# A change to a kernel

A Trainium2 kernel in Tile. Each change is traced through the code before it is run; then its result is given, and at the end why.

## The inputs

From the reference program:

~~~python
D_MODEL = 1024
BATCH = 1
SEQ = 256
DEPTH = 2
CTX_LEN = 256
GRID_W = 64
CONV_DIM = 512
CONV_K = 31
NA_HEADS = 8
HEAD_DIM = 64
NA_DIM = NA_HEADS * HEAD_DIM
NA_KH_MAX = 8
NA_KW = 16
ROPE_THETA = 10000.0
FFN_DIM = 2816
FFN_CONV_K = 3
N_BRANCH = 2
EPS = 1e-6
GLU_END = 2 * CONV_DIM
QKV_END = GLU_END + 3 * NA_DIM
IN_DIM = QKV_END + N_BRANCH * D_MODEL
N_MIXERS = 2
SB_HEADS = 16
SB_HEAD_DIM = D_MODEL // SB_HEADS
Q_BLOCK = 128
D_RNN = (D_MODEL * 5) // 4
LRU_BLOCKS = 10
LRU_BLOCK_W = D_RNN // LRU_BLOCKS
CONV_W = 4
LRU_C = 8.0
D_FF = ((8 * D_MODEL // 3 + 127) // 128) * 128
N_SUB = 3
MACARON_W = 0.5
N_SB_LAYERS = (DEPTH + 1) // 2
N_LRU_LAYERS = DEPTH // 2
_drawn_inputs = setup_inputs
def setup_inputs(seed=0):
    out = dict(first_inputs(seed))
    for name, value in second_inputs(seed + 1).items():
        if name != "x":
            out[name + "_2"] = value
    return out
def setup_inputs(seed=0):
    import zlib
    import numpy as np
    out = dict(_drawn_inputs(seed))
    spreads = {}
    factors = {'norm1_g': 8.0,
     'conv_dw_b': 6.096,
     'conv_ln_g': 8.0,
     'conv_ln_b': 8.0,
     'na_rpb': 8.0,
     'norm2_g': 5.443,
     'ffn_dw_b': 4.849,
     'lru_b_r_2': 7.524,
     'lru_b_i_2': 3.331,
     'final_norm_g_2': 2.803}
    for name, (base, spread) in spreads.items():
        noise = np.random.default_rng([zlib.crc32(name.encode()), seed]).standard_normal(out[name].shape)
        drawn = base * np.exp(spread * noise) if base else spread * noise
        out[name] = jnp.asarray(drawn.astype(out[name].dtype))
    for name, factor in factors.items():
        out[name] = (out[name] * factor).astype(out[name].dtype)
    return out
~~~

## The kernel

This version passes the check below. Parts that the changes do not touch are left out, as marked.

~~~python
import math
from contextlib import ExitStack
import numpy as np
import concourse.bass as bass
import concourse.tile as tile
from concourse import mybir
from concourse._compat import with_exitstack
F32 = mybir.dt.float32
F32R = mybir.dt.float32r
AF = mybir.ActivationFunctionType
ALU = mybir.AluOpType
AX = mybir.AxisListType
P = 128
D = 1024
T = 256
KD = 8
FFN = 2816
KF = 22
CK = 31
CPAD = 15
UW = T + 2 * CPAD
RNN = 1280
KR = 10
EPS = 1e-6
NEG = -1.0e30
N_HALVES = 562
FILL_NS = 15000
C_ID, C_ONE, C_R, C_U, C_TRI, C_COS, C_SIN = 0, 128, 256, 384, 512, 640, 896
NC_COLS = 1152
_VEC = [
# ... lines 31 to 38 left out
VO = {}
# ... lines 40 to 43 left out
NV_COLS = _o
class Weights:
    AHEAD_LOAD = 3
    AHEAD_SPLIT = 2
    def __init__(self, nc, pool_raw, pool_hl, dram):
        self.nc, self.pr, self.ph, self.dram = nc, pool_raw, pool_hl, dram
        self.pos = 0
        self.order = []
        self.raw = {}
        self.hl = {}
        self.n_load = 0
        self.n_split = 0
    def load_to(self, i):
        while self.n_load <= min(i, N_HALVES - 1):
            t = self.pr.tile([P, 1024], F32, tag="raw", name="raw")
            self.nc.sync.dma_start(out=t, in_=self.dram[self.n_load])
            self.raw[self.n_load] = t
            self.n_load += 1
    def split_to(self, i):
        while self.n_split <= min(i, N_HALVES - 1):
            self.load_to(self.n_split)
            r = self.raw.pop(self.n_split)
            h = self.ph.tile([P, 1024], F32R, tag="whi", name="whi")
            l = self.ph.tile([P, 1024], F32R, tag="wlo", name="wlo")
            self.nc.scalar.copy(h, r)
            self.nc.vector.tensor_tensor(l, r, h.bitcast(F32), op=ALU.subtract)
            self.hl[self.n_split] = (h, l)
            self.n_split += 1
            self.load_to(self.n_split + self.AHEAD_LOAD - 1)
    def block(self, key, r0, c0, n=1):
        half, o = divmod(self.pos, 8)
        assert o + n <= 8
        self.split_to(half + self.AHEAD_SPLIT)
        if o == 0:
            self.hl.pop(half - 1, None)
        h, l = self.hl[half]
        self.order.append((key, r0, c0, n))
        self.pos += n
        s = slice(o * P, (o + n) * P)
        return h[:, s], l[:, s]
@with_exitstack
def two_block_kernel(ctx: ExitStack, tc: tile.TileContext, order, xT_d, ctxT_d, wst, mv, vec_d, cst_d, rpb_d, wri_d, out_d):
    nc = tc.nc
    V, S, PE, G = nc.vector, nc.scalar, nc.tensor, nc.gpsimd
    one = ctx.enter_context(tc.tile_pool(name="one", bufs=1))
    praw = ctx.enter_context(tc.tile_pool(name="praw", bufs=4))
    phl = ctx.enter_context(tc.tile_pool(name="phl", bufs=3))
    pada = ctx.enter_context(tc.tile_pool(name="pada", bufs=4))
    ptmp = ctx.enter_context(tc.tile_pool(name="ptmp", bufs=8))
    pbig = ctx.enter_context(tc.tile_pool(name="pbig", bufs=2))
    psml = ctx.enter_context(tc.tile_pool(name="psml", bufs=6))
    pslot = ctx.enter_context(tc.tile_pool(name="pslot", bufs=1))
    pps = ctx.enter_context(tc.tile_pool(name="pps", bufs=6, space=bass.MemoryType.PSUM))
    cst = one.tile([P, NC_COLS], F32, name="cst")
    vec = one.tile([P, NV_COLS], F32, name="vec")
    xT = one.tile([P, KD, 2 * T], F32, name="xT")
    h_hi = one.tile([P, KD, 2 * T], F32R, name="h_hi")
    h_lo = one.tile([P, KD, 2 * T], F32R, name="h_lo")
    ssq = one.tile([P, 2 * T], F32, name="ssq")
    rstd = one.tile([P, 2 * T], F32, name="rstd")
    csil = one.tile([P, 24], F32, name="csil")
    crep = one.tile([P, 2, KD, 2, 16], F32, name="crep")
    mod = one.tile([P, 30 + 12, KD], F32, name="mod")
    eps_c = one.tile([P, 1], F32, name="eps_c")
    am = one.tile([P, 16, KD], F32, name="am")
    ident, ones = cst[:, C_ID:C_ID + P], cst[:, C_ONE:C_ONE + P]
    rmat, umat = cst[:, C_R:C_R + P], cst[:, C_U:C_U + P]
    cos_t, sin_t = cst[:, C_COS:C_COS + T], cst[:, C_SIN:C_SIN + T]
    def vcol(name, i, n=1):
        return vec[:, VO[name] + i:VO[name] + i + n]
    class Slots:
        def __init__(self, first, w, dt=F32):
            self.first, self.w, self.dt, self.t = first, w, dt, {}
        def __getitem__(self, i):
            per = 512 // self.w
            s = i // per
            if self.first + s >= 24:
                if not self.t:
                    self.t[0] = wide()
                return self.t[0][:, i * self.w:i * self.w + self.w]
            if s not in self.t:
                n = f"s{self.first + s}"
                self.t[s] = pslot.tile([P, 512], self.dt, tag=n, name=n)
            o = i % per * self.w
            return self.t[s][:, o:o + self.w]
    def wide():
        return pslot.tile([P, 2288], F32, tag="wide", name="wide")
    def tmp(w=512, dt=F32):
        return ptmp.tile([P, 512], dt, tag="tmp", name="tmp")[:, :w]
    def psum():
        return pps.tile([P, 512], F32, tag="ps", name="ps")
    W = Weights(nc, praw, phl, wst)
    order.append(W)
    mvq = []
    bg = []
    def pump(ns):
        while ns > 0 and bg:
            try:
                ns -= next(bg[0])
            except StopIteration:
                bg.pop(0)
    def finish(g):
        for _ in g:
            pass
        for lst in (bg, mvq):
            if g in lst:
                lst.remove(g)
    ada_loaded = {}
    ada_next = [2 * KD]
    def ada_first():
        for g in range(2):
            for k in range(KD):
                for h in range(2):
                    n = (g * KD + k) * 2 + h
                    if n < 24:
                        t = pslot.tile([P, 512], F32, tag=f"s{n}", name=f"s{n}")
                    elif n < 28:
                        if n == 24:
                            wd = wide()
                        t = wd[:, 512 * (n - 24):512 * (n - 23)]
                    else:
                        t = tmp()
                    nc.sync.dma_start(out=t, in_=mv[g, k, :, 512 * h:512 * h + 512])
                    ada_loaded[g * KD + k, h] = t
    def ada_load(n):
        while ada_next[0] < min(n, 30 * KD):
            g, k = divmod(ada_next[0], KD)
            t = pada.tile([P, 1024], F32, tag="ada", name="ada")
            nc.sync.dma_start(out=t, in_=mv[g, k])
            for h in range(2):
                ada_loaded[ada_next[0], h] = t[:, 512 * h:512 * h + 512]
            ada_next[0] += 1
    def matvec(g, cset, jobs):
        q = pps.tile([P, 512], F32, tag="mv", name="mv", bufs=1)
        for k in range(0, KD, 2):
            n = g * KD + k
            if g > 1:
                ada_load(n + 4)
            for e in range(2):
                for h in range(2):
                    r = 64 * h + 32 * e
                    PE.matmul(
                        q[r:r + 32, :], lhsT=crep[:, cset, k + e].rearrange("p a b -> p (a b)"),
                        rhs=ada_loaded.pop((n + e, h)), start=k == 0, stop=k == KD - 2,
                    )
            if g > 1:
                ada_load(n + 6)
            yield 900
        while fin:
            finalize()
        rows = pada.tile([P, 512], F32, tag="rows", name="rows", bufs=1)
        S.copy(rows, q)
        fin.append((g, rows, jobs))
    def finalize():
        g, rows, jobs = fin.pop(0)
        q = psum()
        for j in range(4):
            PE.transpose(q[:, j * P:j * P + P], rows[:, j * P:j * P + P], ident)
        qv = q.rearrange("p (j h e x) -> p h e j x", j=4, h=2, e=2)
        for v, slot, bcol in jobs:
            m = mod[:, slot, :].rearrange("p (h j) -> p h j", h=2)
            b = vec[:, bcol:bcol + KD].rearrange("p (h j) -> p h j", h=2)
            V.tensor_tensor(m, qv[:, :, 0, :, 16 * v], b, op=ALU.add)
            V.tensor_tensor(m, qv[:, :, 1, :, 16 * v], m, op=ALU.add)
    fin = []
    mv_tasks = {}
    for l in range(2):
        for j in range(6):
            jobs = [(0, l * 6 + j, VO["b_ada"] + 48 * l + 8 * j)]
            if l == 0 or j < 2:
                jobs.append((1, 30 + (j if l == 0 else 6 + j), VO["b_ada"] + 48 * l + 8 * j))
            mv_tasks[l * 6 + j] = matvec(l * 6 + j, 0, jobs)
    for l in range(2):
        for j in range(9):
            s = 12 + 9 * l + j
            mv_tasks[s] = matvec(s, 1, [(0, s, VO["mod_b"] + 72 * l + 8 * j)])
    def fill(steps):
        while steps > 0 and mvq:
            try:
                if next(mvq[0]):
                    steps -= 1
            except StopIteration:
                mvq.pop(0)
    hooks = []
    since = [0]
    def tick(pe_ns):
        if fin:
            finalize()
        if hooks:
            try:
                next(hooks[0])
            except StopIteration:
                hooks.pop(0)
        since[0] += pe_ns
        if since[0] > FILL_NS:
            since[0] -= FILL_NS
            fill(1)
    def drain_hooks():
        while hooks:
            tick(0)
    def need(*slots):
        for s in slots:
            finish(mv_tasks[s])
            while any(f[0] <= s for f in fin):
                finalize()
    def ss_add(k, t0, t1):
        x = xT[:, k, t0:t1]
        if k == 0:
            S.activation(ssq[:, t0:t1], x, AF.Square)
        else:
            q = tmp(t1 - t0)
            S.activation(q, x, AF.Square)
            V.tensor_tensor(ssq[:, t0:t1], ssq[:, t0:t1], q, op=ALU.add)
    def rsqrt(y, q, n, width):
        S.activation(y, q, AF.Abs_reciprocal_sqrt, scale=1.0 / width, bias=eps_c)
        v, t = tmp(n), tmp(n)
        V.tensor_scalar(v, q, -0.5 / width, -0.5 * EPS, op0=ALU.mult, op1=ALU.add)
        V.tensor_tensor(t, y, y, op=ALU.mult)
        V.tensor_tensor(t, t, v, op=ALU.mult)
        V.scalar_tensor_tensor(y, t, 1.5, y, op0=ALU.add, op1=ALU.mult)
    def rstd_of(t0, t1, steps=3):
        n = t1 - t0
        q = psum()
        PE.matmul(q[:, :n], lhsT=ones, rhs=ssq[:, t0:t1], start=True, stop=True)
        fill(steps)
        rsqrt(rstd[:, t0:t1], q[:, :n], n, D)
    lazy = []
    def norm_split(segs):
        def one_tile(k):
            for t0, t1, a, sh in segs:
                hp = tmp(t1 - t0)
                V.scalar_tensor_tensor(
                    hp, xT[:, k, t0:t1], a[:, k:k + 1], rstd[:, t0:t1], op0=ALU.mult, op1=ALU.mult
                )
                s = sh[:, k:k + 1]
                S.activation(h_hi[:, k, t0:t1], hp, AF.Identity, bias=s)
                V.scalar_tensor_tensor(
                    h_lo[:, k, t0:t1], hp, s, h_hi[:, k, t0:t1].bitcast(F32), op0=ALU.add, op1=ALU.subtract
                )
        assert not lazy
        lazy.extend((one_tile, k) for k in range(KD))
    def scaled(slot, sc, g):
        a = am[:, slot]
        V.scalar_tensor_tensor(a, sc, 1.0, g, op0=ALU.add, op1=ALU.mult)
        return a
    def mm3(q, wb, rh, rl, start, stop):
        wh, wl = wb
        PE.matmul(q, lhsT=wh, rhs=rh, start=start, stop=False)
        PE.matmul(q, lhsT=wh, rhs=rl, start=False, stop=False)
        PE.matmul(q, lhsT=wl, rhs=rh, start=False, stop=stop)
    def proj(key, cols, ks, rhs, n, evac, pump_ns, r0=0, group=1):
        i = 0
        while i < len(cols):
            part = cols[i:i + group]
            i += len(part)
            ns = len(part) * len(ks) * 3 * n * 0.425
            qs = [psum() for _ in part]
            for j, k in enumerate(ks):
                for _ in range(2 if j == 0 else 1):
                    if lazy:
                        f, kk = lazy.pop(0)
                        f(kk)
                for q, c in zip(qs, part):
                    rh, rl = rhs(k)
                    mm3(q[:, :n], W.block(key, r0 + k * P, c), rh, rl, j == 0, j == len(ks) - 1)
                if group > 1:
                    pump(pump_ns * group / len(ks))
            if group == 1:
                pump(pump_ns)
            for c, q in zip(part, qs):
                evac(c, q)
            tick(ns)
            group = 1
    def hrhs(t0, t1):
        return lambda k: (h_hi[:, k, t0:t1], h_lo[:, k, t0:t1])
    def split_out(hi, lo, src):
        S.copy(hi, src)
        V.tensor_tensor(lo, src, hi.bitcast(F32), op=ALU.subtract)
    def seg_view(ap, ns):
        return ap.rearrange("p (s t) -> p s t", s=ns)
    def mixer1(l, first_group):
# ... lines 325 to 327 left out
        key = ("w_in", l)
        upad = wide()[:, :4 * ns * UW].rearrange("p (i s t) -> p i s t", s=ns, t=UW)
        cacc = Slots(0, n_tok)
        qT, kT, vt = Slots(4, 512), Slots(8, 512), Slots(12, 512)
# ... lines 332 to 337 left out
        def glu_evac(c, q):
            if c < 512:
                pend[c] = q
                return
            sg = tmp(n_tok)
            S.activation(sg, q[:, :n_tok], AF.Sigmoid)
            i = (c - 512) // P
            V.tensor_tensor(
                upad[:, i, :, CPAD:CPAD + T], seg_view(pend.pop(c - 512)[:, :n_tok], ns), seg_view(sg, ns), op=ALU.mult
            )
        def conv_task():
            for i in range(4):
                acc = seg_view(cacc[i], ns)
                for t in range(CK):
                    w = vcol("conv_dw", (l * CK + t) * 4 + i)
                    src = upad[:, i, :, t:t + T]
                    if t == 0:
                        S.activation(acc, src, AF.Identity, scale=w, bias=vcol("conv_dw_b", l * 4 + i))
                    else:
                        V.scalar_tensor_tensor(acc, src, w, acc, op0=ALU.mult, op1=ALU.add)
                        yield n_tok * 1.04 + 130
        cols = [c for i in range(4) for c in (P * i, 512 + P * i)]
        proj(key, cols, range(KD), hrhs(0, n_tok), n_tok, glu_evac, 0, group=4 if first_group else 1)
        conv = conv_task()
        bg.insert(0, conv)
        def rope(dst):
            yield
            rp = psum()
            PE.matmul(rp[:, :T], lhsT=rmat, rhs=dst, start=True, stop=True)
            t1 = tmp(T)
            V.tensor_tensor(t1, rp[:, :T], sin_t, op=ALU.mult)
            t2 = tmp(T)
            V.tensor_tensor(t2, dst, cos_t, op=ALU.mult)
            V.tensor_tensor(dst, t1, t2, op=ALU.add)
        def q_evac(c, q):
            i = (c - 1024) // P
            S.activation(qT[i][:, :n_tok], q[:, :n_tok], AF.Copy, scale=0.125)
            hooks.append(rope(qT[i][:, :T]))
        def k_evac(c, q):
            i = (c - 1536) // P
            S.copy(kT[i], q)
            hooks.append(rope(kT[i][:, :T]))
        proj(key, [1024 + P * i for i in range(4)], range(KD), hrhs(0, n_tok), n_tok, q_evac, pz)
        proj(key, [1536 + P * i for i in range(4)], range(KD), hrhs(0, 2 * T), 2 * T, k_evac, pz)
        def v_half(half):
            qs = [psum() for _ in range(4)]
            for k in range(KD):
                wh, wl = W.block(key, k * P, 2048 + 256 * half, 2)
                for c in range(4):
                    tk = slice(P * c, P * c + P)
                    PE.matmul(qs[c][:, :T], lhsT=h_hi[:, k, tk], rhs=wh, start=k == 0, stop=False)
                    PE.matmul(qs[c][:, :T], lhsT=h_lo[:, k, tk], rhs=wh, start=False, stop=False)
                    PE.matmul(qs[c][:, :T], lhsT=h_hi[:, k, tk], rhs=wl, start=False, stop=k == KD - 1)
                pump(pz * 0.5)
                if k % 2:
                    tick(2600)
            for c in range(4):
                S.copy(vt[c][:, 256 * half:256 * half + 256], qs[c][:, :T])
        units = [(0, i, qc) for i in range(4) for qc in range(2)]
# ... lines 397 to 399 left out
        halves = [slice(0, 64), slice(64, P)]
        def stage_a(u):
            kind, i, qc = u
            tq = T * kind + P * qc
            qs = [psum() for _ in range(2)]
            for kc in ((0, 1) if kind == 0 else (1,)):
                o = kc * T if kind == 0 else 0
                for q, hp in zip(qs, halves):
                    PE.matmul(
                        q[:, o:o + T], lhsT=qT[i][hp, tq:tq + P], rhs=kT[i][hp, kc * T:kc * T + T], start=True, stop=True
                    )
            ss = []
            for e, q in enumerate(qs):
                if kind == 0:
                    b = psml.tile([P, T], F32, tag="rpb", name="rpb", bufs=2)
                    nc.sync.dma_start(out=b, in_=rpb_d[l, 2 * i + e, qc])
                    s = tmp()
                    S.copy(s[:, T:], q[:, T:])
                    V.tensor_tensor(s[:, :T], q[:, :T], b, op=ALU.add)
                else:
                    s = q[:, :T]
                ss.append(s)
            mxs = []
            for s in ss:
                mx = psml.tile([P, 1], F32, tag="mx", name="mx")
                V.tensor_reduce(mx, s, axis=AX.X, op=ALU.max, negate=True)
                mxs.append(mx)
            for e, s in enumerate(ss):
                p = s if kind == 0 else tmp(T)
                sm = psml.tile([P, 1], F32, tag="sm", name="sm")
                S.activation(p, s, AF.Exp, bias=mxs[e], accum_out=sm)
                probs[u, e] = p, sm
        def stage_n(u):
            for e in range(2):
                p, sm = probs[u, e]
                rc = psml.tile([P, 1], F32, tag="rc", name="rc")
                V.reciprocal(rc, sm)
                if e == 0:
                    S.activation(p, p, AF.Copy, scale=rc)
                else:
                    V.tensor_scalar(p, p, rc, None, op0=ALU.mult)
        def stage_b(u):
            kind, i, qc = u
            nch = 4 if kind == 0 else 2
            for e in range(2):
                p, _ = probs.pop((u, e))
                q = psum()
                for c in range(nch):
                    PE.transpose(q[:, c * P:c * P + P], p[:, c * P:c * P + P], ident)
                if qc == 0:
                    pts[kind, i, e] = pbig.tile([P, 4, T], F32, tag="pt", name="pt")
                S.copy(
                    pts[kind, i, e][:, :nch, qc * P:qc * P + P], q[:, :nch * P].rearrange("p (c q) -> p c q", q=P)
                )
        def stage_c(u):
            kind, i, qc = u
            if qc == 0:
                return
            pt = [pts.pop((kind, i, e)) for e in range(2)]
            o = pps.tile([P, 512], F32, tag="po", name="po", bufs=1)
            chs = range(4) if kind == 0 else range(2, 4)
            for j, c in enumerate(chs):
                for e in range(2):
                    hd = 2 * i + e
                    PE.matmul(
                        o[halves[e], :T], lhsT=vt[c][:, 64 * hd:64 * hd + 64], rhs=pt[e][:, j, :],
                        start=j == 0, stop=j == len(chs) - 1,
                    )
            ts = slice(T * kind, T * kind + T)
            split_out(a_hi[i][:, ts], a_lo[i][:, ts], o[:, :T])
        def unit_at(n):
            return units[n] if 0 <= n < len(units) else None
        v_half(0)
        drain_hooks()
        stage_a(units[0])
        v_half(1)
        stage_n(units[0])
        for n in range(1, len(units) + 2):
            if unit_at(n):
                stage_a(units[n])
            pump(500)
            if unit_at(n - 2):
                stage_b(units[n - 2])
                stage_c(units[n - 2])
            if unit_at(n):
                stage_n(units[n])
            tick(3400)
        gt = Slots(12, n_tok)
        def gate_evac(c, q):
            S.activation(gt[((c - 2560) // P) % 4], q[:, :n_tok], AF.Sigmoid)
        def na_evac(c, q):
            j = c // P
            V.tensor_tensor(m_st[j], q[:, :n_tok], gt[j % 4], op=ALU.mult)
        for jj in range(2):
            proj(key, [3584 + P * (4 * jj + j) for j in range(4)], range(KD), hrhs(0, n_tok), n_tok, gate_evac, pz)
            proj(("w_na_out", l), [P * (4 * jj + j) for j in range(4)], range(4),
                 lambda k: (a_hi[k], a_lo[k]), n_tok, na_evac, pz / 2)
        finish(conv)
        def conv_norm():
            def chan_sum(src):
                t = tmp(n_tok)
                V.tensor_tensor(t, src(0), src(1), op=ALU.add)
                V.tensor_tensor(t, t, src(2), op=ALU.add)
                V.tensor_tensor(t, t, src(3), op=ALU.add)
                return t
            t = chan_sum(lambda i: cacc[i])
            q = psum()
            PE.matmul(q[:, :n_tok], lhsT=ones, rhs=t, start=True, stop=True)
            for i in range(4):
                V.scalar_tensor_tensor(cacc[i], q[:, :n_tok], -1.0 / 512, cacc[i], op0=ALU.mult, op1=ALU.add)
            sq = [tmp(n_tok) for _ in range(4)]
            for i in range(4):
                S.activation(sq[i], cacc[i], AF.Square)
            t = chan_sum(lambda i: sq[i])
            yield
            q = psum()
            PE.matmul(q[:, :n_tok], lhsT=ones, rhs=t, start=True, stop=True)
            rsqrt(rstd[:, :n_tok], q[:, :n_tok], n_tok, 512)
            for i in range(4):
                V.tensor_tensor(cacc[i], cacc[i], rstd[:, :n_tok], op=ALU.mult)
            for i in range(4):
                t = tmp(n_tok)
                S.activation(t, cacc[i], AF.Silu,
                             scale=vcol("conv_ln_g", l * 4 + i), bias=vcol("conv_ln_b", l * 4 + i))
                sil.append(t)
            for i in range(4):
                split_out(c_hi[i], c_lo[i], sil[i])
        sil = []
        gt = Slots(24, n_tok)
        hooks.append(conv_norm())
        def cv_evac(c, q):
            j = c // P
            t = tmp(n_tok)
            V.tensor_tensor(t, q[:, :n_tok], gt[j % 4], op=ALU.mult)
            t2 = tmp(n_tok)
            V.tensor_tensor(t2, t, m_st[j], op=ALU.add)
            split_out(m_hi[j], m_lo[j], t2)
# ... lines 537 to 546 left out
    def residual(gates):
        def evac(c, q):
            j = c // P
            for t0, t1, g in gates:
                V.scalar_tensor_tensor(
                    xT[:, j, t0:t1], q[:, t0:t1], g[:, j:j + 1], xT[:, j, t0:t1], op0=ALU.mult, op1=ALU.add
                )
            ss_add(j, gates[0][0], gates[-1][1])
        return evac
    def conv_ffn(l):
# ... lines 557 to 593 left out
        for hf in range(22 // nk):
# ... lines 595 to 597 left out
            def down_evac(c, q):
                if hf == 22 // nk - 1:
                    return res(c, q)
                j = c // P
                for t0, t1, g in gates:
                    V.scalar_tensor_tensor(
                        xT[:, j, t0:t1], q[:, t0:t1], g[:, j:j + 1], xT[:, j, t0:t1], op0=ALU.mult, op1=ALU.add
                    )
            proj(("w_down", l), [P * j for j in range(KD)], range(nk), lambda k: (u_hi[k], u_lo[k]),
                 n_tok, down_evac, pz, r0=nk * hf * P)
    def sub_mod(l, j, what):
        return mod[:, 12 + 9 * l + 3 * j + what]
    def sub_norm(l, j):
        need(12 + 9 * l + 3 * j, 12 + 9 * l + 3 * j + 1)
        a = scaled(4, sub_mod(l, j, 1), vcol("norm_g_2", (l * 3 + j) * 8, 8))
        rstd_of(0, T)
        norm_split([(0, T, a, sub_mod(l, j, 0))])
    def sub_gate(l, j, half):
        need(12 + 9 * l + 3 * j + 2)
        g = am[:, 5]
        if half:
            V.tensor_scalar(g, sub_mod(l, j, 2), 1.0, 0.5, op0=ALU.add, op1=ALU.mult)
        else:
            V.tensor_scalar(g, sub_mod(l, j, 2), 1.0, None, op0=ALU.add)
        return [(0, T, g)]
    def swiglu(l, j, f):
        u_hi, u_lo = Slots(0, T, F32R), Slots(11, T, F32R)
        pend = {}
        def up_evac(c, q):
            i = c // P
            if i < 22:
                t = tmp(T)
                S.activation(t, q[:, :T], AF.Silu)
                pend[i] = t
                return
            u = tmp(T)
            V.tensor_tensor(u, q[:, :T], pend.pop(i - 22), op=ALU.mult)
            split_out(u_hi[i - 22], u_lo[i - 22], u)
        sub_norm(l, j)
        cols = [c for i in range(22) for c in (P * i, P * (22 + i))]
        proj(("ffn_w_gu_2", l, f), cols, range(KD), hrhs(0, T), T, up_evac, 700, group=4)
        res = residual(sub_gate(l, j, True))
        proj(("ffn_w_down_2", l, f), [P * i for i in range(KD)], range(22), lambda k: (u_hi[k], u_lo[k]),
             T, res, 2500)
    def stick_breaking(l, j):
        qT, kT = Slots(0, T), Slots(4, T)
        vt = Slots(8, 256)
        o_hi, o_lo = Slots(12, T, F32R), Slots(16, T, F32R)
        zt = Slots(20, 512)
        spd = wide()
        key = ("sb_w_qkv_2", 0)
        sub_norm(l, j)
        def q_evac(c, q):
            S.activation(qT[c // P], q[:, :T], AF.Copy, scale=0.125)
        def k_evac(c, q):
            S.copy(kT[(c - D) // P], q[:, :T])
        proj(key, [P * i for i in range(KD)], range(KD), hrhs(0, T), T, q_evac, 900, group=4)
        proj(key, [D + P * i for i in range(KD)], range(KD), hrhs(0, T), T, k_evac, 900)
        for part in range(4):
            qs = [psum() for _ in range(2)]
            for k in range(KD):
                wh, wl = W.block(key, k * P, 2048 + 256 * part, 2)
                for c in range(2):
                    tk = slice(P * c, P * c + P)
                    PE.matmul(qs[c][:, :T], lhsT=h_hi[:, k, tk], rhs=wh, start=k == 0, stop=False)
                    PE.matmul(qs[c][:, :T], lhsT=h_lo[:, k, tk], rhs=wh, start=False, stop=False)
                    PE.matmul(qs[c][:, :T], lhsT=h_hi[:, k, tk], rhs=wl, start=False, stop=k == KD - 1)
                pump(200)
            for c in range(2):
                S.copy(vt[4 * c + part], qs[c][:, :T])
        S.preload_act_table_set("natural_log_exp_and_others")
        zs, sps, ws = {}, {}, {}
        neg = spd[:, 2048:2048 + P]
        V.tensor_scalar(neg, cst[:, C_TRI:C_TRI + P], -NEG, NEG, op0=ALU.mult, op1=ALU.add)
        halves = [slice(0, 64), slice(64, P)]
        def stage_a(i):
            qs = [psum() for _ in range(2)]
            for q, hp in zip(qs, halves):
                PE.matmul(q[:, :T], lhsT=kT[i][hp, :P], rhs=qT[i][hp], start=True, stop=True)
                PE.matmul(q[:, T:T + P], lhsT=kT[i][hp, P:], rhs=qT[i][hp, P:], start=True, stop=True)
            for e, q in enumerate(qs):
                z = zt[2 * (i % 2) + e][:, :384]
                for o in (0, T):
                    V.tensor_tensor(z[:, o:o + P], q[:, o:o + P], neg, op=ALU.add)
                S.copy(z[:, P:T], q[:, P:T])
                az = tmp(384)
                S.activation(az, z, AF.Abs)
                S.activation(az, az, AF.Exp, scale=-1.0)
                S.activation(az, az, AF.Ln, bias=1.0)
                sp = tmp(384)
                V.scalar_tensor_tensor(sp, z, 0.0, az, op0=ALU.max, op1=ALU.add)
                zs[i, e], sps[i, e] = z, sp
        def stage_b(i):
            for e in range(2):
                z, sp = zs.pop((i, e)), sps.pop((i, e))
                q = psum()
                PE.matmul(q[:, :T], lhsT=umat, rhs=sp[:, :T], start=True, stop=True)
                PE.matmul(q[:, P:T], lhsT=ones, rhs=sp[:, T:], start=False, stop=True, skip_group_check=True)
                PE.matmul(q[:, T:384], lhsT=umat, rhs=sp[:, T:], start=True, stop=True, skip_group_check=True)
                d = spd[:, 384 * (2 * (i % 2) + e):384 * (2 * (i % 2) + e + 1)]
                V.tensor_tensor(d, z, q[:, :384], op=ALU.subtract)
                S.activation(d, d, AF.Exp)
                ws[i, e] = d
        def stage_c(i):
            o = pps.tile([P, 512], F32, tag="po", name="po", bufs=1)
            w = [ws.pop((i, e)) for e in range(2)]
            cs = [slice(64 * ((2 * i + e) % 4), 64 * ((2 * i + e) % 4) + 64) for e in range(2)]
            for e in range(2):
                PE.matmul(o[halves[e], :T], lhsT=vt[i // 2][:, cs[e]], rhs=w[e][:, :T], start=True, stop=True)
            for e in range(2):
                PE.matmul(o[halves[e], P:T], lhsT=vt[4 + i // 2][:, cs[e]], rhs=w[e][:, T:], start=False, stop=True,
                          skip_group_check=True)
            split_out(o_hi[i], o_lo[i], o[:, :T])
        for n in range(KD + 2):
            if n < KD:
                stage_a(n)
            if 0 <= n - 1 < KD:
                stage_b(n - 1)
            if 0 <= n - 2 < KD:
                stage_c(n - 2)
        res = residual(sub_gate(l, j, False))
        proj(("sb_w_o_2", 0), [P * i for i in range(KD)], range(KD), lambda k: (o_hi[k], o_lo[k]),
             T, res, 900, group=4)
    def rglru(l, j):
        xc, rg, ig, gt = Slots(0, T), Slots(5, T), Slots(10, T), Slots(15, T)
        wd = wide()
        wri = Slots(20, 512)
        for n in range(4):
            nc.sync.dma_start(out=wri[n], in_=wri_d[:, 512 * n:512 * n + 512])
        nc.sync.dma_start(out=wd[:, :512], in_=wri_d[:, 2048:])
        hxs = [wd[:, 512:771], wd[:, 1024:1283]]
        def wri_block(n):
            t = wri[n // 4] if n < 16 else wd
            return t[:, n % 4 * P:n % 4 * P + P]
        y_hi, y_lo = Slots(0, T, F32R), Slots(5, T, F32R)
        key = ("lru_w_in_2", 0)
        sub_norm(l, j)
        lam = vcol("lru_lambda", 0, KR)
        sc = [psml.tile([P, KR], F32, tag=f"lam{i}", name=f"lam{i}", bufs=1) for i in range(5)]
        e, t, t2, a, s8 = sc
        V.tensor_scalar(t, lam, -1.0, None, op0=ALU.mult)
        V.tensor_tensor(t2, lam, t, op=ALU.min)
        S.activation(e, t2, AF.Exp)
        V.tensor_scalar(t2, e, 2.0, None, op0=ALU.add)
        V.reciprocal(t2, t2)
        V.tensor_tensor(e, e, t2, op=ALU.mult)
        V.tensor_tensor(t2, e, e, op=ALU.mult)
        V.memset(a, 1.0 / 19)
        for c in (17, 15, 13, 11, 9, 7, 5, 3, 1):
            V.tensor_tensor(a, a, t2, op=ALU.mult)
            V.tensor_scalar(a, a, 1.0 / c, None, op0=ALU.add)
        V.tensor_tensor(a, a, e, op=ALU.mult)
        V.tensor_scalar(a, a, 2.0, None, op0=ALU.mult)
        V.scalar_tensor_tensor(a, t, 0.0, a, op0=ALU.max, op1=ALU.add)
        V.tensor_scalar(s8, a, -8.0, None, op0=ALU.mult)
        V.tensor_scalar(a, a, 8.0, None, op0=ALU.mult)
        p8 = a
        for i in range(2):
            V.memset(hxs[i][:, :3], 0.0)
        def xb_evac(c, q):
            i = (c - RNN) // P
            hx = hxs[i % 2]
            V.tensor_copy(hx[:, 3:3 + T], q[:, :T])
            x = xc[i]
            S.activation(x, hx[:, 0:T], AF.Identity, scale=vcol("lru_conv_w", i), bias=vcol("lru_conv_b", i))
            for tap in range(1, 4):
                V.scalar_tensor_tensor(
                    x, hx[:, tap:tap + T], vcol("lru_conv_w", tap * KR + i), x, op0=ALU.mult, op1=ALU.add
                )
            later.append(i)
            if len(later) > 1:
                gates_of(later.pop(0))
        def gates_of(i):
            q = psum()
            PE.matmul(q[:, :T], lhsT=wri_block(i), rhs=xc[i], start=True, stop=True)
            PE.matmul(q[:, T:], lhsT=wri_block(KR + i), rhs=xc[i], start=True, stop=True)
            S.activation(rg[i], q[:, :T], AF.Sigmoid, bias=vcol("lru_b_r", i))
            S.activation(ig[i], q[:, T:], AF.Sigmoid, bias=vcol("lru_b_i", i))
            V.tensor_tensor(ig[i], ig[i], xc[i], op=ALU.mult)
        later = []
        proj(key, [RNN + P * i for i in range(KR)], range(KD), hrhs(0, T), T, xb_evac, 600)
        gates_of(later.pop(0))
        def decay(i):
            S.activation(xc[i], rg[i], AF.Exp, scale=s8[:, i:i + 1])
            S.activation(rg[i], rg[i], AF.Tanh, scale=p8[:, i:i + 1])
            t = tmp(T)
            V.tensor_tensor(t, xc[i], xc[i], op=ALU.mult)
            V.scalar_tensor_tensor(rg[i], t, 1.0, rg[i], op0=ALU.add, op1=ALU.mult)
        def scan(i):
            S.activation(rg[i], rg[i], AF.Sqrt)
            V.tensor_tensor(ig[i], ig[i], rg[i], op=ALU.mult)
            V.tensor_tensor_scan(ig[i], xc[i], ig[i], initial=0.0, op0=ALU.mult, op1=ALU.add)
        def output(i, src):
            t = tmp(T)
            S.activation(t, src, AF.Gelu_apprx_tanh)
            y = tmp(T)
            V.tensor_tensor(y, t, ig[i], op=ALU.mult)
            split_out(y_hi[i], y_lo[i], y)
        def gate_evac(c, q):
            i = c // P
            if i < 6:
                V.tensor_copy(gt[i], q[:, :T])
            if i < 3:
                for n in range(4 * i, min(KR, 4 * i + 4)):
# ... lines 802 to 805 left out
            elif i == 5:
                for n in range(6):
                    output(n, gt[n])
            else:
                output(i, q[:, :T])
        proj(key, [P * i for i in range(KR)], range(KD), hrhs(0, T), T, gate_evac, 0)
        res = residual(sub_gate(l, j, False))
        proj(("lru_w_out_2", 0), [P * i for i in range(KD)], range(KR), lambda k: (y_hi[k], y_lo[k]),
             T, res, 900, group=4)
    with tc.manual_schedule():
        nc.sync.dma_start(out=vec, in_=vec_d)
        ada_first()
        nc.scalar.dma_start(out=xT[:, :, :T], in_=xT_d)
        nc.scalar.dma_start(out=xT[:, :, T:], in_=ctxT_d)
        nc.scalar.dma_start(out=cst, in_=cst_d)
        V.memset(eps_c, EPS)
        ada_load(2 * KD + 4)
        W.load_to(W.AHEAD_LOAD - 1)
        S.activation(csil, vec[:, :24], AF.Silu)
        for i, o in ((0, 0), (1, 8)):
            V.tensor_copy(crep[:, 0, :, i, :], csil[:, o:o + KD].unsqueeze(2).to_broadcast([P, KD, 16]))
            V.tensor_copy(crep[:, 1, :, i, :], csil[:, 16:24].unsqueeze(2).to_broadcast([P, KD, 16]))
        for k in range(KD):
            ss_add(k, 0, 2 * T)
        for l in range(2):
            need(l * 6, l * 6 + 1)
            if l == 0:
                mvq.extend(mv_tasks[s] for s in range(2, 30))
            n1 = vcol("norm1_g", 8 * l, 8)
            cs = 30 + 6 * l
            segs = [
                (0, T, scaled(0, mod[:, l * 6 + 1], n1), mod[:, l * 6]),
                (T, 2 * T, scaled(1, mod[:, cs + 1], n1), mod[:, cs]),
            ]
            rstd_of(0, 2 * T)
            norm_split(segs)
            mixer1(l, True)
            conv_ffn(l)
        rstd_of(0, T)
        for k in range(KD):
            V.scalar_tensor_tensor(
                xT[:, k, :T], xT[:, k, :T], vcol("final_norm_g", k), rstd[:, :T], op0=ALU.mult, op1=ALU.mult
            )
            ss_add(k, 0, T)
        for l in range(2):
            swiglu(l, 0, 0)
            (stick_breaking if l == 0 else rglru)(l, 1)
            swiglu(l, 2, 1)
        rstd_of(0, T)
        for k in range(KD):
            o = tmp(T)
            V.scalar_tensor_tensor(
                o, xT[:, k, :T], vcol("final_norm_g_2", k), rstd[:, :T], op0=ALU.mult, op1=ALU.mult
            )
            nc.sync.dma_start(out=out_d[k], in_=o)
        assert W.pos == 8 * N_HALVES, W.pos
def _constants():
# ... lines 863 to 867 left out
    for p in range(P):
        if first[p]:
            c[p + 16, C_R + p] = -1.0
        else:
            c[p - 16, C_R + p] = 1.0
    c[:, C_U:C_U + P] = i[:, None] >= i[None, :]
# ... lines 874 to 881 left out
def _rpb(rpb):
    t = np.arange(T)
    r, c = t // 64, t % 64
    start = np.clip(c - 8, 0, 48)
    inside = (c[None, :] >= start[:, None]) & (c[None, :] < start[:, None] + 16)
    dr = r[None, :] - r[:, None] + 7
    dc = np.clip(c[None, :] - c[:, None] + 15, 0, 30)
    out = np.where(inside, rpb[:, :, dr, dc], np.float32(NEG))
    return np.ascontiguousarray(out.reshape(2, 8, 2, P, T))
def kernel(**inputs):
# ... lines 892 to 905 left out
    mv = np.concatenate([
        a["w_ada"].reshape(2, KD, P, 6, D).transpose(0, 3, 1, 2, 4).reshape(12, KD, P, D),
        a["mod_w_2"].reshape(2, KD, P, 9, D).transpose(0, 3, 1, 2, 4).reshape(18, KD, P, D),
    ])
    wri = np.concatenate([a["lru_w_r_2"][0], a["lru_w_i_2"][0]]).transpose(1, 0, 2).reshape(P, 20 * P)
# ... lines 911 to 916 left out
    args = [nc.dram_tensor(f"in_{n}", s, F32, kind="ExternalInput").ap() for n, s in shapes.items()]
    args.append(nc.dram_tensor("out_0", (KD, P, T), F32, kind="ExternalOutput").ap())
    order = []
    with _tile.TileContext(nc) as tc:
        two_block_kernel(tc, order, *args)
    def mat(key):
        w = a[key[0]]
        for i in key[1:]:
            w = w[i]
        return w
# ... lines 927 to 929 left out
    for key, r0, c0, n in order[0].order:
        if key not in mats:
# ... lines 932 to 941 left out
~~~

## The check

Each version is built for the chip and then run in the instruction-level simulator with its race detector on. The run must end, and the outputs must be finite and agree with the reference within bounds. A version can fail by a data race, a semaphore race, a deadlock, NaN or inf, wrong values, a read of memory that it has not written, or a refusal by the build. The simulator fills memory that was never written with NaN and refuses most reads of bytes that still belong to an earlier tile. Tile gives a tile its slot at its first write; tiles of one tag take their slots in the order in which the code first writes them, while other ready work may be reordered; a deadlock over slots is found when the kernel is built.

## Change 1, to the kernel above

~~~diff
--- before.py
+++ after.py
@@ -93,7 +93,7 @@
     pbig = ctx.enter_context(tc.tile_pool(name="pbig", bufs=2))
     psml = ctx.enter_context(tc.tile_pool(name="psml", bufs=6))
     pslot = ctx.enter_context(tc.tile_pool(name="pslot", bufs=1))
-    pps = ctx.enter_context(tc.tile_pool(name="pps", bufs=6, space=bass.MemoryType.PSUM))
+    pps = ctx.enter_context(tc.tile_pool(name="pps", bufs=5, space=bass.MemoryType.PSUM))
     cst = one.tile([P, NC_COLS], F32, name="cst")
     vec = one.tile([P, NV_COLS], F32, name="vec")
     xT = one.tile([P, KD, 2 * T], F32, name="xT")
@@ -174,7 +174,7 @@
                 ada_loaded[ada_next[0], h] = t[:, 512 * h:512 * h + 512]
             ada_next[0] += 1
     def matvec(g, cset, jobs):
-        q = pps.tile([P, 512], F32, tag="mv", name="mv", bufs=1)
+        q = pps.tile([P, 512], F32, tag="mv", name="mv", bufs=2)
         for k in range(0, KD, 2):
             n = g * KD + k
             if g > 1:
@@ -263,9 +263,10 @@
         V.scalar_tensor_tensor(y, t, 1.5, y, op0=ALU.add, op1=ALU.mult)
     def rstd_of(t0, t1, steps=3):
         n = t1 - t0
+        fill(1)
         q = psum()
         PE.matmul(q[:, :n], lhsT=ones, rhs=ssq[:, t0:t1], start=True, stop=True)
-        fill(steps)
+        fill(steps - 1)
         rsqrt(rstd[:, t0:t1], q[:, :n], n, D)
     lazy = []
     def norm_split(segs):
@@ -474,13 +475,14 @@
         stage_a(units[0])
         v_half(1)
         stage_n(units[0])
-        for n in range(1, len(units) + 2):
+        for n in range(1, len(units) + 3):
+            if unit_at(n - 3):
+                stage_c(units[n - 3])
+            if unit_at(n - 2):
+                stage_b(units[n - 2])
             if unit_at(n):
                 stage_a(units[n])
-            pump(500)
-            if unit_at(n - 2):
-                stage_b(units[n - 2])
-                stage_c(units[n - 2])
+            pump(700)
             if unit_at(n):
                 stage_n(units[n])
             tick(3400)
@@ -643,8 +645,6 @@
         qT, kT = Slots(0, T), Slots(4, T)
         vt = Slots(8, 256)
         o_hi, o_lo = Slots(12, T, F32R), Slots(16, T, F32R)
-        zt = Slots(20, 512)
-        spd = wide()
         key = ("sb_w_qkv_2", 0)
         sub_norm(l, j)
         def q_evac(c, q):
@@ -666,72 +666,66 @@
             for c in range(2):
                 S.copy(vt[4 * c + part], qs[c][:, :T])
         S.preload_act_table_set("natural_log_exp_and_others")
-        zs, sps, ws = {}, {}, {}
-        neg = spd[:, 2048:2048 + P]
+        ws = {}
+        wd = wide()
+        sps = [wd[:, 768 * e:768 * e + 768] for e in range(2)]
+        neg = wd[:, 1536:1536 + P]
+        zt = [xT[:, 3 * e:3 * e + 3, T:] for e in range(2)]
         V.tensor_scalar(neg, cst[:, C_TRI:C_TRI + P], -NEG, NEG, op0=ALU.mult, op1=ALU.add)
+        dt = [Slots(20, 512), Slots(22, 512)]
         halves = [slice(0, 64), slice(64, P)]
         def stage_a(i):
             qs = [psum() for _ in range(2)]
             for q, hp in zip(qs, halves):
                 PE.matmul(q[:, :T], lhsT=kT[i][hp, :P], rhs=qT[i][hp], start=True, stop=True)
+            for q, hp in zip(qs, halves):
                 PE.matmul(q[:, T:T + P], lhsT=kT[i][hp, P:], rhs=qT[i][hp, P:], start=True, stop=True)
+            z = zt[i % 2]
             for e, q in enumerate(qs):
-                z = zt[2 * (i % 2) + e][:, :384]
-                for o in (0, T):
-                    V.tensor_tensor(z[:, o:o + P], q[:, o:o + P], neg, op=ALU.add)
-                S.copy(z[:, P:T], q[:, P:T])
-                az = tmp(384)
-                S.activation(az, z, AF.Abs)
-                S.activation(az, az, AF.Exp, scale=-1.0)
-                S.activation(az, az, AF.Ln, bias=1.0)
-                sp = tmp(384)
-                V.scalar_tensor_tensor(sp, z, 0.0, az, op0=ALU.max, op1=ALU.add)
-                zs[i, e], sps[i, e] = z, sp
+                V.tensor_tensor(z[:, e, :P], q[:, :P], neg, op=ALU.add)
+                V.tensor_tensor(z[:, 2, P * e:P * e + P], q[:, T:T + P], neg, op=ALU.add)
+                S.copy(z[:, e, P:], q[:, P:T])
+            sp = sps[i % 2].rearrange("p (a t) -> p a t", t=T)
+            S.activation(sp, z, AF.Abs)
+            S.activation(sp, sp, AF.Exp, scale=-1.0)
+            S.activation(sp, sp, AF.Ln, bias=1.0)
+            V.scalar_tensor_tensor(sp, z, 0.0, sp, op0=ALU.max, op1=ALU.add)
+        def heads(ap):
+            return ap.rearrange("p (e t) -> p e t", e=2)
         def stage_b(i):
-            for e in range(2):
-                z, sp = zs.pop((i, e)), sps.pop((i, e))
-                q = psum()
-                PE.matmul(q[:, :T], lhsT=umat, rhs=sp[:, :T], start=True, stop=True)
-                PE.matmul(q[:, P:T], lhsT=ones, rhs=sp[:, T:], start=False, stop=True, skip_group_check=True)
-                PE.matmul(q[:, T:384], lhsT=umat, rhs=sp[:, T:], start=True, stop=True, skip_group_check=True)
-                d = spd[:, 384 * (2 * (i % 2) + e):384 * (2 * (i % 2) + e + 1)]
-                V.tensor_tensor(d, z, q[:, :384], op=ALU.subtract)
-                S.activation(d, d, AF.Exp)
-                ws[i, e] = d
+            sp, z = sps[i % 2], zt[i % 2]
+            qa, qb = psum(), psum()
+            PE.matmul(qa, lhsT=umat, rhs=sp[:, :512], start=True, stop=True)
+            PE.matmul(heads(qa)[:, :, P:], lhsT=ones, rhs=sp[:, 512:], start=False, stop=True, skip_group_check=True)
+            PE.matmul(qb[:, :T], lhsT=umat, rhs=sp[:, 512:], start=True, stop=True)
+            da, db = dt[i % 2][0], dt[i % 2][1][:, :T]
+            V.tensor_tensor(heads(da), z[:, :2], heads(qa), op=ALU.subtract)
+            V.tensor_tensor(db, z[:, 2], qb[:, :T], op=ALU.subtract)
+            S.activation(da, da, AF.Exp)
+            S.activation(db, db, AF.Exp)
+            ws[i] = da, db
         def stage_c(i):
             o = pps.tile([P, 512], F32, tag="po", name="po", bufs=1)
-            w = [ws.pop((i, e)) for e in range(2)]
+            da, db = ws.pop(i)
             cs = [slice(64 * ((2 * i + e) % 4), 64 * ((2 * i + e) % 4) + 64) for e in range(2)]
             for e in range(2):
-                PE.matmul(o[halves[e], :T], lhsT=vt[i // 2][:, cs[e]], rhs=w[e][:, :T], start=True, stop=True)
+                PE.matmul(o[halves[e], :T], lhsT=vt[i // 2][:, cs[e]], rhs=da[:, T * e:T * e + T], start=True, stop=True)
             for e in range(2):
-                PE.matmul(o[halves[e], P:T], lhsT=vt[4 + i // 2][:, cs[e]], rhs=w[e][:, T:], start=False, stop=True,
-                          skip_group_check=True)
+                PE.matmul(o[halves[e], P:T], lhsT=vt[4 + i // 2][:, cs[e]], rhs=db[:, P * e:P * e + P],
+                          start=False, stop=True, skip_group_check=True)
             split_out(o_hi[i], o_lo[i], o[:, :T])
         for n in range(KD + 2):
+            if 0 <= n - 2 < KD:
+                stage_c(n - 2)
+            if 0 <= n - 1 < KD:
+                stage_b(n - 1)
             if n < KD:
                 stage_a(n)
-            if 0 <= n - 1 < KD:
-                stage_b(n - 1)
-            if 0 <= n - 2 < KD:
-                stage_c(n - 2)
+            tick(3700)
         res = residual(sub_gate(l, j, False))
         proj(("sb_w_o_2", 0), [P * i for i in range(KD)], range(KD), lambda k: (o_hi[k], o_lo[k]),
              T, res, 900, group=4)
-    def rglru(l, j):
-        xc, rg, ig, gt = Slots(0, T), Slots(5, T), Slots(10, T), Slots(15, T)
-        wd = wide()
-        wri = Slots(20, 512)
-        for n in range(4):
-            nc.sync.dma_start(out=wri[n], in_=wri_d[:, 512 * n:512 * n + 512])
-        nc.sync.dma_start(out=wd[:, :512], in_=wri_d[:, 2048:])
-        hxs = [wd[:, 512:771], wd[:, 1024:1283]]
-        def wri_block(n):
-            t = wri[n // 4] if n < 16 else wd
-            return t[:, n % 4 * P:n % 4 * P + P]
-        y_hi, y_lo = Slots(0, T, F32R), Slots(5, T, F32R)
-        key = ("lru_w_in_2", 0)
-        sub_norm(l, j)
+    def lambda_rates():
         lam = vcol("lru_lambda", 0, KR)
         sc = [psml.tile([P, KR], F32, tag=f"lam{i}", name=f"lam{i}", bufs=1) for i in range(5)]
         e, t, t2, a, s8 = sc
@@ -752,6 +746,21 @@
         V.tensor_scalar(s8, a, -8.0, None, op0=ALU.mult)
         V.tensor_scalar(a, a, 8.0, None, op0=ALU.mult)
         p8 = a
+        return s8, p8
+    def rglru(l, j):
+        xc, rg, ig, gt = Slots(0, T), Slots(5, T), Slots(10, T), Slots(15, T)
+        wd = wide()
+        wri = Slots(20, 512)
+        for n in range(4):
+            nc.sync.dma_start(out=wri[n], in_=wri_d[:, 512 * n:512 * n + 512])
+        nc.sync.dma_start(out=wd[:, :512], in_=wri_d[:, 2048:])
+        hxs = [wd[:, 512:771], wd[:, 1024:1283]]
+        def wri_block(n):
+            t = wri[n // 4] if n < 16 else wd
+            return t[:, n % 4 * P:n % 4 * P + P]
+        y_hi, y_lo = Slots(0, T, F32R), Slots(5, T, F32R)
+        key = ("lru_w_in_2", 0)
+        sub_norm(l, j)
         for i in range(2):
             V.memset(hxs[i][:, :3], 0.0)
         def xb_evac(c, q):
@@ -765,7 +774,7 @@
                     x, hx[:, tap:tap + T], vcol("lru_conv_w", tap * KR + i), x, op0=ALU.mult, op1=ALU.add
                 )
             later.append(i)
-            if len(later) > 1:
+            if len(later) > 2:
                 gates_of(later.pop(0))
         def gates_of(i):
             q = psum()
@@ -776,12 +785,13 @@
             V.tensor_tensor(ig[i], ig[i], xc[i], op=ALU.mult)
         later = []
         proj(key, [RNN + P * i for i in range(KR)], range(KD), hrhs(0, T), T, xb_evac, 600)
-        gates_of(later.pop(0))
+        while later:
+            gates_of(later.pop(0))
         def decay(i):
             S.activation(xc[i], rg[i], AF.Exp, scale=s8[:, i:i + 1])
             S.activation(rg[i], rg[i], AF.Tanh, scale=p8[:, i:i + 1])
             t = tmp(T)
-            V.tensor_tensor(t, xc[i], xc[i], op=ALU.mult)
+            S.activation(t, xc[i], AF.Square)
             V.scalar_tensor_tensor(rg[i], t, 1.0, rg[i], op0=ALU.add, op1=ALU.mult)
         def scan(i):
             S.activation(rg[i], rg[i], AF.Sqrt)
@@ -827,6 +837,7 @@
             V.tensor_copy(crep[:, 1, :, i, :], csil[:, 16:24].unsqueeze(2).to_broadcast([P, KD, 16]))
         for k in range(KD):
             ss_add(k, 0, 2 * T)
+        s8, p8 = lambda_rates()
         for l in range(2):
             need(l * 6, l * 6 + 1)
             if l == 0:
~~~

### Trace

1. The hunks in diff order.
 - `pps` bufs goes from 6 to 5, and `mv` bufs from 1 to 2.
 - `rstd_of`: one `fill` step moves ahead of `psum()`.
 - `mixer1`: the loop becomes c(n-3), b(n-2), a(n), `pump(700)`, with two trips becoming three past the end.
 - `stick_breaking`: z moves into `xT[:, 0:6, T:]`, sp into `wide`, d into s20..s23. Heads are batched, the stages reordered and a `tick` added.
 - The lambda arithmetic moves to the kernel start as `lambda_rates`.
 - `rglru`: `later` is one deeper, and a V multiply becomes an S Square.

2. PSUM total. Tags are `ps` 5, `mv` 2, `po` 1, each [P,512] F32 = 2048 bytes, one bank. That is 8 of 8 banks, as before, so space closes.

3. Does any place hold more than five `ps` tiles? `v_half` holds 4 through k=0..7. Inside it `tick(2600)` may run `finalize` (one `psum()`, consumed by V adds in the same call) and one rope (one `psum()`, read by `t1`'s V op in the same step). These come one after the other, so the peak is 4+1 = 5. The slots come from a free pool, so the fifth bank can circulate. `proj` with `group=4` holds 4; `lazy` and `conv_task` take none, and the tick follows the evacuations. The `group=1` GLU case holds one in `pend`, one being built, then one from tick: at most 2 at a time plus slack. `conv_ffn` is partly left out, so its peak cannot be counted here.

4. The `mv` tag with two slots. `q` is first written at k=0 of a task and last read by `S.copy(rows, q)`. A second slot only loosens the wait. `rows` stays at bufs=1, and `while fin: finalize()` empties it before the next copy.

5. `rstd_of`. `fill(1)` then `fill(2)` gives the same three steps. Could it touch `ssq` or `am`? `matvec` writes `q`, `rows` and `mod` slots, but neither `ssq` nor `am`. `pada`: at k, tiles n..n+3 are live (4); after two are used, `ada_load(n+6)` makes n+2..n+5, again 4. Printed needs run 0,1 then 12,13,14,... with no gap, so extra fills do not jump ahead of an unconsumed tile.

6. `mixer1` order. Old: n=2 b0 c0; n=3 b1 c1. New: n=2 b0; n=3 c0 b1; n=4 c1 b2. The relative sequence b0 c0 b1 c1 b2 is identical. Tag `pt` (bufs 2) takes two tiles at b of `qc == 0`; c of the matching `qc == 1` unit still precedes the next such b, whatever order the unprinted unit lines give. `probs` is set at a(n), normalised at the end of trip n, and popped at trip n+2. Live `tmp` tiles fall from 6 to 4 before a(n). The last trip is n=len+2, which runs c(len-1), so no `a_hi` piece is missed. `gt = Slots(12)` follows after every `vt` read.

7. `zt` in `xT`. Is the context half still wanted? After the first block the printed lines touch `xT[:, k, :T]`, `ss_add(k, 0, T)` and residual with `(0, T, g)`. Nothing reads columns 256..511 again, and `xT` is an ordinary tile, so hazards against earlier reads are tracked. Views: e=0 uses k 0..2, e=1 uses k 3..5, each [P,3,256].

8. Full coverage of z before Abs. e=0 writes [0,:128], [0,128:], [2,0:128]; e=1 writes [1,:128], [1,128:], [2,128:256]. All 768 columns are written, so no NaN remnant.

9. `wide`. sps cover 0..767 and 768..1535; `neg` is 1536..1663; the width is 2288. `neg` is written before the first stage_a. `wide` has one slot, taken at that write; earlier holders have been issued in full. sp is written by Abs as a whole before its in-place Exp and Ln.

10. `dt`: `Slots(20,512)` indices 0,1 give s20, s21; `Slots(22,512)` gives s22, s23, both below 24, so the wide fallback is not taken. `swiglu`'s `Slots(11, T)` used s11..s21, whose last reads are the down projection issued earlier. `o_lo` ends at s19. No overlap.

11. Pipeline trips. n=0: a0. n=1: b0, a1. n=2: c0, b1, a2. n=8: c6, b7. n=9: c7. a2 rewrites sps[0] and zt[0], last read by b0 at n=1. b2 at n=3 rewrites dt[0], last read by c0 at n=2. Each overwrite is issued after its reader, and Tile adds the waits.

12. Written-bits in stage_b. `PE.matmul(qa, ... start=True)` covers all 512 columns, setting every bit. Then `heads(qa)[:, :, P:]`, columns 128..255 and 384..511, with `start=False` adds 256 columns of `sp[:, 512:]`: first 128 for head 0, next 128 for head 1. The Trainium skill says a write without the first flag accumulates where the bit is set, and that strided output touches only its addressed columns. The sums equal the old per-head ones. `qb` is another bank, so its start clears nothing of `qa`. Is the out [P,2,128] against rhs [P,256] legal? Element counts agree, one bank is written, and partitions come from dim 0; the Trainium skill calls a non-contiguous PSUM pattern slow, not illegal. How the builder compares ranks is not visible, so a little doubt stays.

13. stage_a reordering: q0 from partitions 0-63, q1 from 64-127, in separate banks. Each bank sees one row tile until it is evacuated, so the row-tile conflict does not arise. The second start clears bits on finished data only.

14. Operands. `V.tensor_tensor(heads(da), z[:, :2], heads(qa))` has [P,2,256] on all three, with one PSUM input. `db` is [P,256] throughout. stage_c reads `da[:, T*e:]` (256) and `db[:, P*e:]` (128), matching the former `w[e]`. Both starts of `o` precede both accumulates, as before. Masked entries: z near -1e30, so sp = 0 and exp(d) = 0, finite.

15. `tick(3700)` holds no unevacuated `ps` tile at its place: c, b and a have emitted their readers. It may run `matvec` with `S.copy`; copy is in every table set. Five slots serve b's 2 and a's 2.

16. `lambda_rates` needs only `vec`, loaded by DMA first. The five `lam` tags have bufs=1 and one tile each, so long lifetimes block nobody. `s8, p8` are bound in the enclosing function before `rglru` runs, and `rglru`'s printed lines assign neither; `decay` closes over them.

17. `later`: at i=2 gates_of(0); at i=9 gates_of(7); the `while` then does 8 and 9. `xc[i]` persists and `hxs` is not read by the gates. Square on S gives the same xc squared.

18. The riskiest new access is the strided accumulate `heads(qa)[:, :, P:]`; it closes on the full-width `start=True` matmul just above. Next is five `ps` banks under `v_half`, closing at exactly 4+1. No fault was found in the printed lines; the forecast is that it passes.

Verdict before the run: it passes the check (chance of passing: 87 in 100).

### Result

The version passed the check.

## Why change 1 passed

A near version failed with a data race:

~~~text
PsumBankConflict: PSUM bank conflict (core 0): PE WRITE(ps_14896) and the earlier PE WRITE(ps_14896) both use PSUM bank 6, partitions 0-31, and nothing orders them: the earlier instruction is PE instruction #8920 and engine PE is only synchronized with PE instructions through #8847. PSUM collision: two Tensor Engine matmuls from different row tiles (stationary operands at SBUF partitions 0 and 64, tiling mode 64x128) write the same PSUM bank quadrant (partitions 0-127 and 0-127) without ordering. The PE array runs different row tiles of one tiling mode concurrently; on trn2 this is NRT error 1004 (PSUM_COLLISION) at 4 or more fp32 columns per matmul and silently wrong sums at 1-2 columns.
[cut]
~~~

From that version to this one:

~~~diff
--- before.py
+++ after.py
@@ -667,43 +667,39 @@
                 S.copy(vt[4 * c + part], qs[c][:, :T])
         S.preload_act_table_set("natural_log_exp_and_others")
-        sps, ws = {}, {}
+        ws = {}
         wd = wide()
-        zt = [wd[:, 768 * e:768 * e + 768] for e in range(2)]
+        sps = [wd[:, 768 * e:768 * e + 768] for e in range(2)]
         neg = wd[:, 1536:1536 + P]
+        zt = [xT[:, 3 * e:3 * e + 3, T:] for e in range(2)]
         V.tensor_scalar(neg, cst[:, C_TRI:C_TRI + P], -NEG, NEG, op0=ALU.mult, op1=ALU.add)
-        neg2 = neg.unsqueeze(1).to_broadcast([P, 2, P])
-        spd = [xT[:, 3 * e:3 * e + 3, T:] for e in range(2)]
         dt = [Slots(20, 512), Slots(22, 512)]
         halves = [slice(0, 64), slice(64, P)]
-        def rows3(ap):
-            return ap.rearrange("p (a t) -> p a t", t=T)
-        def pairs(ap):
-            return ap.rearrange("p (a t) -> p a t", t=P)
         def stage_a(i):
-            qa, qb = psum(), psum()
-            for e, hp in enumerate(halves):
-                PE.matmul(qa[:, T * e:T * e + T], lhsT=kT[i][hp, :P], rhs=qT[i][hp], start=True, stop=True)
-            for e, hp in enumerate(halves):
-                PE.matmul(qb[:, P * e:P * e + P], lhsT=kT[i][hp, P:], rhs=qT[i][hp, P:], start=True, stop=True)
+            qs = [psum() for _ in range(2)]
+            for q, hp in zip(qs, halves):
+                PE.matmul(q[:, :T], lhsT=kT[i][hp, :P], rhs=qT[i][hp], start=True, stop=True)
+            for q, hp in zip(qs, halves):
+                PE.matmul(q[:, T:T + P], lhsT=kT[i][hp, P:], rhs=qT[i][hp, P:], start=True, stop=True)
             z = zt[i % 2]
-            za, zb = pairs(z[:, :512]), pairs(z[:, 512:])
-            V.tensor_tensor(za[:, 0::2], pairs(qa)[:, 0::2], neg2, op=ALU.add)
-            S.copy(za[:, 1::2], pairs(qa)[:, 1::2])
-            V.tensor_tensor(zb, pairs(qb[:, :T]), neg2, op=ALU.add)
-            sp = spd[i % 2]
-            S.activation(sp, rows3(z), AF.Abs)
+            for e, q in enumerate(qs):
+                V.tensor_tensor(z[:, e, :P], q[:, :P], neg, op=ALU.add)
+                V.tensor_tensor(z[:, 2, P * e:P * e + P], q[:, T:T + P], neg, op=ALU.add)
+                S.copy(z[:, e, P:], q[:, P:T])
+            sp = sps[i % 2].rearrange("p (a t) -> p a t", t=T)
+            S.activation(sp, z, AF.Abs)
             S.activation(sp, sp, AF.Exp, scale=-1.0)
             S.activation(sp, sp, AF.Ln, bias=1.0)
-            V.scalar_tensor_tensor(sp, rows3(z), 0.0, sp, op0=ALU.max, op1=ALU.add)
+            V.scalar_tensor_tensor(sp, z, 0.0, sp, op0=ALU.max, op1=ALU.add)
+        def heads(ap):
+            return ap.rearrange("p (e t) -> p e t", e=2)
         def stage_b(i):
-            sp, z = spd[i % 2], zt[i % 2]
+            sp, z = sps[i % 2], zt[i % 2]
             qa, qb = psum(), psum()
-            PE.matmul(qa, lhsT=umat, rhs=sp[:, 0:2], start=True, stop=True)
-            PE.matmul(pairs(qa)[:, 1::2], lhsT=ones, rhs=sp[:, 2].rearrange("p (a t) -> p a t", t=P),
-                      start=False, stop=True, skip_group_check=True)
-            PE.matmul(qb[:, :T], lhsT=umat, rhs=sp[:, 2], start=True, stop=True)
+            PE.matmul(qa, lhsT=umat, rhs=sp[:, :512], start=True, stop=True)
+            PE.matmul(heads(qa)[:, :, P:], lhsT=ones, rhs=sp[:, 512:], start=False, stop=True, skip_group_check=True)
+            PE.matmul(qb[:, :T], lhsT=umat, rhs=sp[:, 512:], start=True, stop=True)
             da, db = dt[i % 2][0], dt[i % 2][1][:, :T]
-            V.tensor_tensor(da, z[:, :512], qa, op=ALU.subtract)
-            V.tensor_tensor(db, z[:, 512:], qb[:, :T], op=ALU.subtract)
+            V.tensor_tensor(heads(da), z[:, :2], heads(qa), op=ALU.subtract)
+            V.tensor_tensor(db, z[:, 2], qb[:, :T], op=ALU.subtract)
             S.activation(da, da, AF.Exp)
             S.activation(db, db, AF.Exp)
~~~

The easiest place to break is `stage_a` of `stick_breaking`. Head 0 multiplies from partitions 0-63 and head 1 from 64-127 (`halves`), so adjacent matmuls come from different row tiles, each writing 128 output partitions.

The line that keeps this right is `qs = [psum() for _ in range(2)]` with `zip(qs, halves)`. Each head owns one bank, and both its score pieces go there. A bank thus sees one row tile until V and S evacuate it, and its reuse waits on those reads.

The near version allocated `qa, qb = psum(), psum()` by score piece. It wrote `qa[:, T * e:T * e + T]` for both heads, then `qb[:, P * e:P * e + P]` for both. The message reports row tiles at SBUF partitions 0 and 64, mode 64x128, writing one bank quadrant with nothing that orders them. It does not say which pair, but these two are the only such pairs that the diff to the passing version removes. Disjoint columns do not help.

The rule stands in the message and in the Trainium skill's PSUM page: different row tiles may not write one bank at the same time, and software must order them. Tile gives two TensorE writes to one bank queue order only. The kernel before the change also had one `psum()` per head. A chip run of either version is not run.

The trace in hindsight. The forecast was right. Step 13 decided it: separate banks, one row tile each. Step 18 nevertheless named the strided accumulate as riskiest.

Step 5 is false in "Printed needs run 0,1 then 12,13,14,... with no gap": `need(l * 6, l * 6 + 1)` also gives 6,7 at l=1, and the printed list skips 2-5 and 8-11. Step 6 is false in "fall from 6 to 4 before a(n)": before `stage_a` they fall from 4 to 2; 6 to 4 is the count after it.

Steps 3, 6, 7 and 9 rested partly on left-out lines (`conv_ffn`, the unit list, earlier holders of `wide`). The pass settles, for build and simulator, the rank doubt in step 12 and five `ps` slots.

To carry over. When matmuls of one tiling mode whose stationary operands start at different partitions (here 0 and 64) are batched or regrouped, check that no two of them write the same PSUM bank quadrant without a sync between, even at disjoint columns.
